# A change to a kernel

A Trainium2 kernel in Tile. Each change is traced through the code before it is run; then its result is given, and at the end why.

## The inputs

From the reference program:

~~~python
D_MODEL = 1024
BATCH = 1
SEQ = 1024
DEPTH = 2
PLE_DIM = 256
N_EVEN = (DEPTH + 1) // 2
N_ODD = DEPTH // 2
S5_WIDTH = D_MODEL // 2
S5_GROUP = 16
S5_GROUPS = S5_WIDTH // S5_GROUP
S5_STATE = 64
SB_HEAD_DIM = 64
SB_HEADS = (D_MODEL // 2) // SB_HEAD_DIM
SB_WIDTH = SB_HEADS * SB_HEAD_DIM
MIX_WIDTH = S5_WIDTH + SB_WIDTH
IN_WIDTH = S5_WIDTH + 3 * SB_WIDTH
Q_BLOCK = 128
POOL_WINDOWS = (2, 4, 8, 16)
POOL_GROUP = D_MODEL // len(POOL_WINDOWS)
D_FF = 4 * D_MODEL
EPS = 1e-6
DT_MIN = 1e-3
DT_MAX = 1e-1
kernel_name = "hybrid_s5_stickbreak_pool_trunk"
_first_inputs = setup_inputs
_narrow_inputs = setup_inputs
~~~

The reference program's inputs, by name, type and shape:

~~~text
x: float32 [1, 1024, 1024]
p: float32 [2, 1, 1024, 256]
ln_mix_even: float32 [1, 1024]
w_in_even: float32 [1, 1024, 2048]
s5_lambda_re: float32 [1, 32, 64]
s5_lambda_im: float32 [1, 32, 64]
s5_log_dt: float32 [1, 32]
s5_b_re: float32 [1, 32, 64, 16]
s5_b_im: float32 [1, 32, 64, 16]
s5_c_re: float32 [1, 32, 16, 64]
s5_c_im: float32 [1, 32, 16, 64]
s5_d: float32 [1, 512]
s5_w_glu: float32 [1, 512, 512]
sb_q_gain: float32 [1, 64]
sb_k_gain: float32 [1, 64]
w_out_even: float32 [1, 1024, 1024]
ln_mix_odd: float32 [1, 1024]
pool_w: float32 [1, 4, 256, 256]
pool_scale: float32 [1, 1024]
ln_mlp: float32 [2, 1024]
w_mlp_up: float32 [2, 1024, 4096]
w_mlp_down: float32 [2, 4096, 1024]
ln_ple: float32 [2, 1024]
w_ple_gate: float32 [2, 1024, 1024]
w_ple_up: float32 [2, 256, 1024]
~~~

## The kernel

This version passes the check below. Parts that the changes do not touch are left out, as marked.

~~~python
import itertools
import math
from contextlib import ExitStack
import numpy as np
import concourse.bass as bass
import concourse.tile as tile
from concourse import mybir
from concourse.masks import make_identity
F32 = mybir.dt.float32
F32R = mybir.dt.float32r
BF16 = mybir.dt.bfloat16
I32 = mybir.dt.int32
AF = mybir.ActivationFunctionType
ALU = mybir.AluOpType
PSUM = bass.MemoryType.PSUM
P = 128
SEQ = 1024
HT = 512
EPS = 1e-6
LN2_HI = 0.693359375
LN2_LO = -2.12194440e-4
PIO2_1 = 1.5703125
PIO2_2 = 4.837512969970703125e-4
PIO2_3 = 7.549789948768648e-8
MAGIC = 12582912.0
NEG = -1.0e30
CST, CST_N = {}, 0
# ... lines 28 to 30 left out
GAIN_N = 62
G_EVEN, G_ODD, G_POOL, G_MLP, G_PLE = 0, 8, 16, (24, 32), (40, 48)
class Kern:
    def __init__(self, ctx, tc, A):
        self.tc, self.nc, self.A = tc, tc.nc, A
        self.sb = ctx.enter_context(tc.tile_pool(name="sb", bufs=1))
        self.hi = ctx.enter_context(tc.tile_pool(name="hi", bufs=1))
        self.ps = ctx.enter_context(tc.tile_pool(name="ps", bufs=1, space=PSUM))
        self.bufs = dict(t2=3, acc=2, u=26, at=8, wq=4, r0=1, r1=1, wr=2, wh=8, mm=2, z=2, b=2, av=1, st=1)
        self.n = 0
    def t(self, shape, tag, dt=F32, name=None, bufs=None):
        self.n += 1
        if bufs is None:
            bufs = self.bufs.get(tag, 1)
        pool = self.sb if tag in ("u", "at", "wh") else self.hi
        return pool.tile(shape, dt, tag=tag, name=f"{name or tag}_{self.n}", bufs=bufs)
    def u(self, shape, name, dt=F32):
        return self.t(shape, "u", dt, name)
    def a(self, shape, name, dt=F32):
        return self.t(shape, "at", dt, name)
    def p(self, shape, tag, dt=F32):
        self.n += 1
        return self.ps.tile(shape, dt, tag=tag, name=f"{tag}_{self.n}", bufs=self.bufs[tag])
    def const(self, shape, name, dt=F32):
        return self.hi.tile(shape, dt, tag="c_" + name, name=name, bufs=1)
    def consts(self):
        nc, A, v = self.nc, self.A, self.nc.vector
# ... lines 58 to 76 left out
    def s5_block(self):
        self.blk = [[self.t([P, 1024], "wh", name="s5blk"), 0] for _ in range(4)]
    def s5t(self, shape, dt=F32):
        n = int(np.prod(shape[1:]))
        b = next(b for b in self.blk if b[1] + n <= 1024)
        ap = b[0][0:shape[0], b[1]:b[1] + n]
        b[1] += n
        if dt != F32:
            ap = ap.bitcast(dt)
        if len(shape) > 2:
            names = "abcd"[:len(shape) - 1]
            ap = ap.rearrange(f"p ({' '.join(names)}) -> p {' '.join(names)}", **dict(zip(names, shape[1:])))
        return ap
    def s5_small(self, name):
        if name not in self.small:
            self.small[name] = self.s5t([P, 16])
        return self.small[name]
# ... lines 94 to 113 left out
        k, r, r2, ps, pc, m, m1 = (self.s5_small(f"sc{i}") for i in range(7))
# ... lines 115 to 145 left out
    def s5_params(self):
        nc, A = self.nc, self.A
# ... lines 148 to 166 left out
        S = self.s5_small
# ... lines 168 to 178 left out
        AR, AI = AR2[:, :, 0, :], AI2[:, :, 0, :]
# ... lines 180 to 276 left out
        for lo in (0, 4):
# ... lines 278 to 285 left out
    def s5_pass(self, gt):
# ... lines 287 to 289 left out
        Y = self.Y[gt]
# ... lines 291 to 318 left out
        M = self.a([P, 8, P], "M")
# ... lines 320 to 325 left out
        VT = self.t([P, 8, P], "wq", name="VT")
# ... lines 327 to 341 left out
        U = self.a([P, 8, P], "U")
        for hb in range(2):
            pt = self.p([P, 4, P], "z")
            for i in range(4):
                nc.tensor.transpose(pt[:, i], uT[:, 4 * hb + i].rearrange("p r h -> p (r h)"), self.ident)
            nc.scalar.copy(out=U[:, 4 * hb:4 * hb + 4], in_=pt)
        yield
        co, si = tab[:, 0], tab[:, 1]
        V = []
        for ri in range(2):
            pv = self.p([P, 4, P], "z")
            for gl in range(8):
                m, g2 = gl // 2, gl % 2
                nc.tensor.matmul(pv[64 * g2:64 * g2 + 64, m], VT[:, 2 * m + ri, 64 * g2:64 * g2 + 64], U[:, gl],
                                 start=True, stop=True)
            V.append(pv)
        yield
        tt = lambda e, o, a, b, op: e.tensor_tensor(out=o, in0=a, in1=b, op=op)
        W, S = (self.t([P, 2, 4, P], "wq", name=nm) for nm in "WS")
        for ri in range(2):
# ... lines 362 to 365 left out
            for m in range(4):
                v.tensor_tensor_scan(out=S[:, ri, m], data0=self.mag8[:, 4 * gt + m:4 * gt + m + 1].to_broadcast([P, P]),
                                     data1=a[:, m], initial=0.0, op0=ALU.mult, op1=ALU.add)
            yield
        X = self.a([P, 2, 4, P], "X")
# ... lines 371 to 379 left out
        py = [self.p([P, 4, P], "z") for _ in range(2)]
# ... lines 381 to 390 left out
            nc.scalar.copy(out=yT[:, :, g2::2, :].rearrange("p t g h -> p g t h"),
                           in_=py[g2].rearrange("p g (t h) -> p g t h", h=16))
        yield
        for hb in range(2):
            pt = self.p([P, 4, P], "z")
            for i in range(4):
                nc.tensor.transpose(pt[:, i], yT[:, 4 * hb + i].rearrange("p g h -> p (g h)"), self.ident)
            self.last_y = nc.scalar.copy(out=Y[:, 4 * hb:4 * hb + 4, :], in_=pt)
        yield
    def split(self, src, hi, lo, hi_eng="a", lo_eng="v"):
        nc = self.nc
        if hi_eng == "a":
            nc.scalar.copy(out=hi, in_=src)
        else:
            nc.vector.tensor_copy(out=hi, in_=src)
        e = nc.vector if lo_eng == "v" else nc.gpsimd
        e.tensor_tensor(out=lo, in0=src, in1=hi.bitcast(F32), op=ALU.subtract)
    def act(self, K, name, tag="u"):
        out = []
        for k in range(0, K, 2):
            tg = tag if isinstance(tag, str) else tag[k // 2]
            hi, lo = (self.t([P, 2, HT], tg, F32R, name + e) for e in "hl")
            out += [(hi[:, i, :], lo[:, i, :]) for i in range(2)]
        return out
    def wload(self, src, K, tags=("wr", "wh"), hi_eng="a"):
        raw = self.t([P, 1024], tags[0], name="wr")
        hi, lo = (self.t([P, 1024], tags[1], F32R, name="w") for _ in range(2))
        self.nc.sync.dma_start(out=raw, in_=src)
        self.split(raw, hi, lo, hi_eng)
        return tuple(t.rearrange("p (k n) -> p k n", k=K) for t in (hi, lo))
    def gemm(self, ps, w, m, x, first=True, last=True, turn=0, going=False):
        K = len(x)
        cs = slice(m * P, (m + 1) * P)
        for n in range(K):
            k = (n + turn) % K
            (wh, wl), (xh, xl) = (w[0][:, k, cs], w[1][:, k, cs]), x[k]
            for i, (a, b) in enumerate(((wh, xh), (wl, xh), (wh, xl))):
                self.nc.tensor.matmul(ps, a, b, start=(first and n == 0 and i == 0),
                                      stop=(last and n == K - 1 and i == 2), skip_group_check=going)
    def gemm_wide(self, ps, w, x):
        for k in range(8):
            xh, xl = x[k]
            for i in range(3):
                for p, (wh, wl) in zip(ps, w):
                    a, b = ((wh, xh), (wl, xh), (wh, xl))[i]
                    self.nc.tensor.matmul(p, a[:, k], b, start=(k == 0 and i == 0), stop=(k == 7 and i == 2))
    def norm_add(self, hf, x, add_eng):
        nc = self.nc
        if self.acc[hf] is None:
            self.acc[hf] = self.t([P, HT], "acc")
            nc.scalar.activation(out=self.acc[hf], in_=x, func=AF.Square)
        else:
            sq = self.t([P, HT], "t2", name="sq")
            nc.scalar.activation(out=sq, in_=x, func=AF.Square)
            e = nc.vector if add_eng == "v" else nc.gpsimd
            e.tensor_tensor(out=self.acc[hf], in0=self.acc[hf], in1=sq, op=ALU.add)
    def rsqrt(self, ps, n, out):
        nc, v = self.nc, self.nc.vector
        a = self.t([P, HT], "t2", name="ra")
        nc.scalar.activation(out=a, in_=ps, func=AF.Ln, bias=self.eps, scale=1.0 / n)
        nc.scalar.activation(out=out, in_=a, func=AF.Exp, scale=-0.5)
        nc.scalar.activation(out=a, in_=out, func=AF.Square)
        v.scalar_tensor_tensor(out=a, in0=ps, scalar=n * EPS, in1=a, op0=ALU.add, op1=ALU.mult)
        v.tensor_scalar(out=a, in0=a, scalar1=-0.5 / n, scalar2=1.5, op0=ALU.mult, op1=ALU.add)
        v.tensor_tensor(out=out, in0=out, in1=a, op=ALU.mult)
    def norm_end(self, hf):
        ps = self.p([P, HT], "st")
        self.nc.tensor.matmul(ps, self.ones, self.acc[hf], start=True, stop=True)
        self.r[hf] = self.t([P, HT], f"r{hf}")
        self.rsqrt(ps, 1024.0, self.r[hf])
    def order(self, ins, after):
        if after is not None:
            self.tc.add_manual_dep(ins.ins, after.ins.name, mybir.DependencyInfo(
                mybir.DependencyClass.NoSync, mybir.DependencyReason.DATA), reason="order")
    def gained(self, x, gcol, hi, lo):
        g = self.gain[:, gcol:gcol + 1]
        self.nc.scalar.activation(out=hi, in_=x, func=AF.Copy, scale=g)
        self.nc.vector.scalar_tensor_tensor(out=lo, in0=x, scalar=g, in1=hi.bitcast(F32), op0=ALU.mult, op1=ALU.subtract)
    def plain(self, hf, k, x, out):
        if self.open[hf] % 8 == 0:
            self.acc[hf] = None
        self.open[hf] += 1
        g = self.gain[:, G_PLE[1] + k:G_PLE[1] + k + 1]
        self.nc.scalar.activation(out=out, in_=x, func=AF.Copy, scale=g)
        self.norm_add(hf, x, "v")
    def final(self, hf, k, x, gcol, add_eng="v", tag="u"):
        if self.open[hf] % 8 == 0:
            self.acc[hf], self.xg[hf] = None, self.act(8, "xg", tag)
        self.open[hf] += 1
        self.gained(x, gcol + k, *self.xg[hf][k])
        self.norm_add(hf, x, add_eng)
    def load_x(self, hf, after=None):
        x = []
        for k in range(0, 8, 2):
            t = self.u([P, 2, HT], "x")
            self.order(self.nc.sync.dma_start(out=t, in_=self.A["x"][hf][:, k:k + 2, :]), after)
            x += [t[:, 0, :], t[:, 1, :]]
        return x
    def proj_u(self):
        nc = self.nc
        self.gain = self.const([P, GAIN_N], "gain")
        nc.sync.dma_start(out=self.gain[:, 0:60], in_=self.A["gain"])
        x = [[self.u([P, 2, HT], "x") for _ in range(4)] for hf in range(2)]
        load = lambda hf, k: nc.sync.dma_start(out=x[hf][k], in_=self.A["x"][hf][:, 2 * k:2 * k + 2, :])
        w = [[self.t([P, 1024], tag, dt) for tag, dt in (("wr", F32), ("at", F32R), ("at", F32R))] for _ in range(2)]
        def wpart(i, b):
            raw, hi, lo = (t[:, b * HT:(b + 1) * HT] for t in w[i])
            nc.sync.dma_start(out=raw, in_=self.A["w_in"][i][:, b * HT:(b + 1) * HT])
            self.split(raw, hi, lo)
        for k in range(4):
            if k == 0:
# ... lines 502 to 506 left out
                continue
            load(0, k)
            for i in range(2):
                self.final(0, 2 * k + i, x[0][k][:, i, :], G_EVEN, "g")
        w = [tuple(t.rearrange("p (k n) -> p k n", k=8) for t in hl[1:]) for hl in w]
        for j in (2, 3):
            w.append(self.wload(self.A["w_in"][j], 8, ("wr", ("at", "wq")[j - 2])))
        self.consts()
        for k in range(4):
            load(1, k)
        ps = [self.p([P, HT], tag) for tag in "zzbb"]
        self.gemm_wide(ps[0:2], w[0:2], self.xg[0])
        self.norm_end(0)
        self.gemm_wide(ps[2:4], w[2:4], self.xg[0])
        for k in range(8):
            self.final(1, k, x[1][k // 2][:, k % 2, :], G_EVEN, "v")
        for j in range(4):
            self.put_u(0, j, ps[j])
        for j in range(4):
            ps = self.p([P, HT], "mm")
            self.gemm(ps, w[j], 0, self.xg[1])
            if j == 0:
                self.norm_end(1)
            self.put_u(1, j, ps)
            yield
    def proj(self, hf, m0, put, ws):
        for j in range(4):
            ps = self.p([P, HT], "mm")
            self.gemm(ps, next(ws), 0, self.xg[hf])
            put(hf, j, ps)
            yield
    def ahead(self, n, loads):
        ready = [load() for load in loads[:n]]
        for i in range(len(loads)):
            yield ready.pop(0)
            if i + n < len(loads):
                ready.append(loads[i + n]())
    def put_u(self, hf, j, ps):
        sp = lambda x: x.rearrange("p (c t) -> p c t", t=8)
        self.nc.vector.tensor_tensor(out=self.Y[j][:, :, 64 * hf:64 * hf + 64].rearrange("p t c -> p c t"),
                                     in0=sp(ps), in1=sp(self.r[hf]), op=ALU.mult)
    def qk_dst(self, which, hf, j):
        return (self.k if which else self.q)[hf][j // 2][:, j % 2, :]
    def put_qk(self, which, hf, j, ps):
        nc, v = self.nc, self.nc.vector
        if j == 0:
            self.sqs = []
# ... lines 554 to 556 left out
        nc.scalar.activation(out=sq, in_=d, func=AF.Square)
        self.sqs.append(sq)
        if j == 3:
            self.st = self.p([P, HT], "st")
            for i, sq in enumerate(self.sqs):
                nc.tensor.matmul(self.st[32 * i:32 * i + 32], self.sel, sq, start=True, stop=True)
        if j == 3:
# ... lines 564 to 566 left out
            nc.scalar.copy(out=hi, in_=r)
            v.scalar_tensor_tensor(out=r4, in0=hi.bitcast(F32), scalar=self.gain[:, 59:60], in1=r, op0=ALU.mult, op1=ALU.subtract)
            for i in range(4):
                pb = self.p([P, HT], "b")
# ... lines 571 to 573 left out
    def put_v(self, hf, j, ps):
        nc = self.nc
        t = self.t([P, HT], "t2", name="vT")
        nc.vector.tensor_tensor(out=t, in0=ps, in1=self.r[hf], op=ALU.mult)
        pt = self.p([P, 4, P], "b")
        for i in range(4):
            nc.tensor.transpose(pt[:, i], t[:, i * P:(i + 1) * P], self.ident)
        nc.scalar.copy(out=self.v[2 * hf + j // 2][:, :, j % 2 * P:j % 2 * P + P], in_=pt)
    def attention(self):
        nc, v = self.nc, self.nc.vector
        self.av = [[], []]
        units = [(hf, pair, i, hs) for hf in range(2) for pair in range(4) for i in range(4)
                 for hs in (((0, 1),), ((0,), (1,)))[hf]]
        state = {}
        banks = itertools.cycle("z"), itertools.cycle(("z", "z", "st"))
        def scores(new):
            hf, pair, i, _ = new[0]
            N = (4 * hf + i + 1) * P
            heads = []
            for unit in new:
                W = len(unit[3]) * N
# ... lines 595 to 613 left out
        def softplus(unit):
            zs, na, rz, N = state[unit]
            nc.scalar.activation(out=na, in_=na, func=AF.Exp)
            nc.scalar.activation(out=na, in_=na, func=AF.Ln, bias=1.0)
            for n in range(len(unit[3])):
                rev = slice((n + 1) * N - 1, n * N - 1 if n else None, -1)
                v.tensor_tensor_scan(out=rz[:, rev], data0=na[:, rev], data1=rz[:, rev], initial=0.0, op0=ALU.add, op1=ALU.add)
        def weights(unit):
            zs, na, rz, N = state[unit]
            v.tensor_tensor(out=zs, in0=zs, in1=rz, op=ALU.subtract)
            nc.scalar.activation(out=zs, in_=zs, func=AF.Exp)
        def turned(unit):
            zs, wT, _, N = state[unit]
            n_all = len(unit[3]) * N // P
            for k0 in range(0, n_all, 4):
                k1 = min(n_all, k0 + 4)
                pt = self.p([P, HT], "b")
                for kb in range(k0, k1):
                    nc.tensor.transpose(pt[:, (kb - k0) * P:(kb - k0 + 1) * P], zs[:, kb * P:(kb + 1) * P], self.ident)
                nc.scalar.copy(out=wT[:, k0 * P:k1 * P], in_=pt[:, 0:(k1 - k0) * P])
        def values(done):
            hf, pair, i, _ = done[0]
            nk = 4 * hf + i + 1
# ... lines 637 to 641 left out
            for kb in range(nk):
                for o in range(2):
                    cs = slice(pair % 2 * P + o * 64, pair % 2 * P + o * 64 + 64)
                    w, at = (wT[0], o * nk + kb) if len(wT) == 1 else (wT[o], kb)
                    nc.tensor.matmul(self.avp[64 * o:64 * o + 64, i * P:(i + 1) * P], self.v[kb // 4 * 2 + pair // 2][:, kb % 4, cs],
                                     w[:, at * P:(at + 1) * P], start=(kb == 0), stop=(kb == nk - 1))
            if i == 3:
                self.split(self.avp, *self.av[hf][pair])
        for n in range(len(units) + 4):
            back = lambda lag: units[n - lag] if 0 <= n - lag < len(units) else (None, None, None, None)
            if back(4)[0] == 0:
                values([back(4)])
# ... lines 654 to 668 left out
    def glu(self):
# ... lines 670 to 675 left out
        yield
        w = [self.wload(self.A["w_glu"][i], 4) for i in range(2)]
        sp = lambda x: x.rearrange("p (t c) -> p t c", t=8)
        e = [self.u([P, 8, P], "e") for _ in range(4)]
        for hf in range(2):
# ... lines 681 to 684 left out
            for m in range(4):
                ps = self.p([P, HT], "mm")
                self.gemm(ps, w[m // 2], m % 2, Yp)
                nc.scalar.activation(out=e[m][:, :, cs], in_=sp(ps), func=AF.Exp, scale=-1.0)
                if hf == 1:
                    nc.scalar.activation(out=e[m], in_=e[m], func=AF.Ln, bias=1.0)
                    nc.scalar.activation(out=e[m], in_=e[m], func=AF.Exp, scale=-1.0)
                    nc.vector.tensor_tensor(out=self.Y[m], in0=self.Y[m], in1=e[m], op=ALU.mult)
                yield
    def out_s5(self, hf, h):
        mix = self.act(4, "mix")
        for m in range(4):
            nat = lambda x: x.rearrange("p (c t) -> p t c", t=8)
            self.split(self.Y[m][:, :, 64 * hf:64 * hf + 64], *(nat(x) for x in mix[m]))
        yield from self.w_out(0, hf, mix, h)
    def w_out(self, part, hf, mix, h, tag="wh"):
        for n in range(8):
            if n % 2 == 0:
                w = self.wload(self.A["w_out"][4 * part + n // 2], 4, ("wr", tag))
            ps = self.p([P, HT], "mm")
            self.gemm(ps, w, n % 2, mix)
            self.nc.vector.tensor_tensor(out=h[n], in0=h[n], in1=ps, op=ALU.add)
            if part == 1:
                self.final(hf, n, h[n], G_MLP[0], "v")
            yield
    def mlp(self, i, f, halves, h, tag="at"):
        nc, v = self.nc, self.nc.vector
        load = lambda m: self.wload(self.A["w_up"][i, 4 * f + m], 8)
        n_up = 2 if tag == "wh" else 4
        up = [load(m) for m in range(n_up)]
        hid = {}
        for hf in halves:
            x = self.xg[hf]
            hid[hf] = self.act(4, "hid", tag)
            for m in range(4):
                ps = self.p([P, HT], "mm")
                self.gemm(ps, up[m], 0, x)
                if self.r[hf] is None:
                    self.norm_end(hf)
                hi, lo = hid[hf][m]
                t = self.t([P, HT], "t2", name="relu")
                v.scalar_tensor_tensor(out=t, in0=ps, scalar=0.0, in1=self.r[hf], op0=ALU.max, op1=ALU.mult)
                nc.scalar.activation(out=hi, in_=t, func=AF.Square)
                nc.scalar.activation(out=t, in_=t, func=AF.Square)
                v.tensor_tensor(out=lo, in0=t, in1=hi.bitcast(F32), op=ALU.subtract)
                if m + n_up < 4:
                    up.append(load(m + n_up))
                yield
        dn = None
        for hf in halves:
            for m in range(8):
                ps = self.p([P, HT], "mm")
                if m % 2 == 0:
                    dn = self.wload(self.A["w_down"][i, 4 * f + m // 2], 4)
                self.gemm(ps, dn, m % 2, hid[hf])
                v.tensor_tensor(out=h[hf][m], in0=h[hf][m], in1=ps, op=ALU.add)
                yield
    def order7(self, i, f, nm, h, xq):
        A, H = self.A, {}
        up, down = {}, {}
        for a in range(2):
            for b in range(2):
                if nm == 2:
                    up[a, b] = [A["w_up"][i, 4 * f + 2 * a + b]]
                    down[a, b] = [A["w_down"][i, 4 * f + 2 * b + a]]
                else:
                    up[a, b] = [A["w_up"][i, 4 * f + 4 * a + 2 * b + j] for j in range(2)]
                    down[a, b] = [A["w_down"][i, 4 * f + 4 * b + 2 * j + a] for j in range(2)]
        H = {}
        U = dict(order=(1, 2, 5, 6, 7, 3, 4), src=up, K=4, T=nm, prep=self.prep_x, X=xq, put=self.put_up, H=H, nm=nm)
        D = dict(order=(1, 5, 6, 7, 3, 4, 2), src=down, K=nm, T=4, prep=self.prep_h, H=H, put=self.put_down, h=h, nm=nm)
        return [U, D]
    TAGS7 = {(0, 0): "wq", (0, 1): "u", (1, 0): "wq", (1, 1): "wr"}
    def load7(self, ph, *quads):
        q = ph.setdefault("q", {})
        for ab in quads:
            q[ab] = []
            for src in ph["src"][ab]:
                t = self.t([P, 1024], self.TAGS7[ab], name="q7")
                self.nc.sync.dma_start(out=t, in_=src)
                q[ab].append(t)
    def wsplit7(self, raws):
        out = []
        for x in raws:
            hi, lo = (self.t([P, 1024], "wh", F32R, name="w") for _ in range(2))
            self.split(x, hi, lo)
            out.append((hi, lo))
        return out
    def comb(self, o, a, b, op, eng="v"):
        (self.nc.vector if eng == "v" else self.nc.gpsimd).tensor_tensor(out=o, in0=a, in1=b, op=op)
    def prep_w(self, ph, n):
        q = ph["q"]
        q11, q12, q21, q22 = q[0, 0], q[0, 1], q[1, 0], q[1, 1]
        to, a, b, op = {5: (q21, q21, q22, ALU.add), 6: (q11, q21, q11, ALU.add), 7: (q21, q11, q22, ALU.subtract),
                        3: (q11, q11, q12, ALU.add)}.get(n, ((), (), (), None))
        for z in zip(to, a, b):
            self.comb(*z, op)
        return self.wsplit7({1: q11, 2: q12, 5: q21, 6: q11, 7: q21, 3: q11, 4: q22}[n])
# ... lines 783 to 795 left out
    def pair7(self, nm):
        return tuple(self.t([P, 2, HT], "at", F32R, nm + e) for e in "hl")
    def less(self, o, a, b):
        self.nc.vector.scalar_tensor_tensor(out=o, in0=a, scalar=-1.0, in1=b, op0=ALU.mult, op1=ALU.subtract)
    def prep_x(self, ph, n):
        x11, x21, x22, t2 = ph["X"]
# ... lines 802 to 814 left out
    def prep_x_gate(self, ph, n):
        x11, x21, x22, t2 = ph["X"]
        out = []
        for j in range(2):
            hi, lo = self.pair7("xs")
            if n in (1, 6, 2, 3):
                self.split({1: x11, 6: t2, 2: x21, 3: x22}[n][j], hi, lo)
            else:
                a, b = {5: (x22, t2), 7: (t2, x11), 4: (t2, x21)}[n]
                for e in range(2):
                    t = self.t([P, HT], "t2", name="xt")
                    self.comb(t, a[j][:, e, :], b[j][:, e, :], ALU.subtract)
                    self.split(t, hi[:, e, :], lo[:, e, :])
            out += [(hi[:, e, :], lo[:, e, :]) for e in range(2)]
        return out
    def prep_h(self, ph, n):
        H = ph["H"]
        h11, h12, h21, h22 = (H.get(ab) for ab in ((0, 0), (0, 1), (1, 0), (1, 1)))
        src = {1: h11, 5: h11, 6: h11, 2: h21, 7: h12, 3: h22, 4: h11}[n]
        out = []
        for j in range(ph["nm"] // 2):
            if n in (5, 7):
                a, b = {5: (h11, h12), 7: (h22, h12)}[n]
                self.comb(src[j], a[j], b[j], ALU.subtract)
            elif n in (6, 4):
                self.less(h11[j], h11[j], {6: h22, 4: h21}[n][j])
# ... lines 841 to 844 left out
    def put_up(self, ph, n, t, ps):
        nc, v = self.nc, self.nc.vector
        H = ph["H"]
        add = lambda x: v.tensor_tensor(out=x, in0=x, in1=ps, op=ALU.add)
        def tile(a, b):
            if t == 0 and (a, b) not in H:
                H[a, b] = [self.u([P, 2, HT], "H") for _ in range(ph["nm"] // 2)]
            return H[a, b][t // 2][:, t % 2, :]
        def end(x, src, sign):
            nc.scalar.activation(out=x, in_=src, func=AF.Relu, scale=sign)
            nc.scalar.activation(out=x, in_=x, func=AF.Square)
        if n == 1:
            nc.scalar.copy(out=tile(0, 0), in_=ps)
        elif n == 5:
            nc.scalar.copy(out=tile(1, 1), in_=ps)
        elif n == 6:
            nc.scalar.copy(out=tile(0, 1), in_=ps)
        elif n == 4:
            end(tile(1, 0), ps, -1.0)
        else:
            a, b, sign = {2: (0, 0, 1.0), 7: (1, 1, -1.0), 3: (0, 1, 1.0)}[n]
            x = tile(a, b)
            add(x)
            end(x, x, sign)
    def gate(self, ph, n, part, x, bank):
        nc, v = self.nc, self.nc.vector
        H = ph["H"]
        done = {6: (0, 1), 1: (0, 0), 7: (1, 1), 4: (1, 0)}.get(n)
        pu = {}
        def fetch():
            a, hf = done[0], 1 - done[1]
            for src, key, make in ((self.A["w_pu"][1, a], ("w", a), self.u), (self.A["p"][1, hf], ("p", hf), self.a)):
                if self.held.get(key[0], (None,))[0] != key:
                    raw = self.t([P, 1024], "wq", name="pl")
                    nc.sync.dma_start(out=raw, in_=src)
                    hi, lo = (make([P, 1024], "pl", F32R) for _ in range(2))
                    self.split(raw, hi, lo)
                    self.held[key[0]] = key, (hi, lo)
        def embed():
            w, e = (tuple(y.rearrange("p (k n) -> p k n", k=2) for y in self.held[key][1]) for key in "wp")
            for t in range(4):
                pu[t] = bank()
                self.gemm(pu[t], w, t, [tuple(y[:, k, :] for y in e) for k in range(2)])
        def tile(a, b, t):
            if (a, b) not in H:
                H[a, b] = [self.u([P, 2, HT], "H") for _ in range(2)]
            return H[a, b][t // 2][:, t % 2, :]
        def put(t, ps):
# ... lines 893 to 900 left out
            elif n == 6:
                to((1, 1), (1, 1))
                self.comb(tile(0, 1, t), tile(0, 1, t), tile(1, 1, t), ALU.add)
                to((1, 0), (1, 0))
            elif n == 7:
                to((1, 0), (1, 0))
                to((1, 1), (1, 1))
            if done:
                m, hf = 4 * done[0] + t, 1 - done[1]
                y, hk = tile(*done, t), ph["h"][hf][m]
                for cs in (slice(0, HT),) if (n, t) != (4, 3) else (slice(0, 256), slice(256, HT)):
                    tt = lambda o, a, b, op: v.tensor_tensor(out=o[:, cs], in0=a[:, cs], in1=b[:, cs], op=op)
                    if n == 4:
                        tt(y, y, ps, ALU.subtract)
                    tt(y, y, self.r[hf], ALU.mult)
                    nc.scalar.activation(out=y[:, cs], in_=y[:, cs], func=AF.Sigmoid)
                    tt(y, y, pu[t], ALU.mult)
                    if n == 4 and t < 3:
                        self.comb(hk, hk, y, ALU.add)
                    else:
                        tt(hk, hk, y, ALU.add)
                    nc.sync.dma_start(out=self.A["out"][m, :, hf * HT + cs.start:hf * HT + cs.stop], in_=hk[:, cs])
        if done:
            fetch()
        if n == 4:
            embed()
            for t in range(4):
                ps = bank()
                for k in range(4):
                    self.gemm(ps, part(k), t, [x[k]], k == 0, k == 3)
                put(t, ps)
            return
        ps = [bank() for _ in range(4)]
        for k in range(4):
            for t in range(4):
                self.gemm(ps[t], part(k), t, [x[k]], k == 0, k == 3)
        if n == 1:
            self.preload()
            for hf in (0, 1):
                self.norm_end(hf)
        if done:
            embed()
        for t in range(4):
            put(t, ps[t])
    def put_down(self, ph, n, t, ps):
        hA, hB = ph["h"]
        x, op = {1: (hB[t], ALU.add), 2: (hB[t], ALU.add), 5: (hA[4 + t], ALU.subtract), 6: (hA[t], ALU.add),
                 7: (hA[4 + t], ALU.subtract), 3: (hA[t], ALU.add), 4: (hB[4 + t], ALU.subtract)}[n]
        self.nc.vector.tensor_tensor(out=x, in0=x, in1=ps, op=op)
    BANKS7 = ("z", "z", "b", "b"), ("mm", "mm", "av", "st")
    FREE7 = {"up": {7: ((0, 0),), 3: ((1, 0), (0, 1)), 4: ((1, 1),)}, "down": {7: ((0, 0),), 3: ((1, 0),), 4: ((1, 1),), 2: ((0, 1),)}}
    def seven(self, phases, after=lambda ph, n: None):
        jobs = [(p, n) for p in range(len(phases)) for n in phases[p]["order"]]
        turn = itertools.count()
        chain = {}
        def prep(p, n):
            ph = phases[p]
            x = ph["prep"](ph, n)
            w = ph.get("prep_w", self.prep_w)(ph, n)
            if "gate" not in ph and p + 1 < len(phases):
                self.load7(phases[p + 1], *self.FREE7["up" if ph["order"][1] == 2 else "down"].get(n, ()))
            return w, x
        def banks(p, n, T):
            which = {1: 0, 6: 0, 7: 0, 4: 0, 5: 1, 3: 1, 2: 2}[n]
            if n in (1, 5, 2):
                tags = self.BANKS7[(p + min(which, 1)) % 2]
                chain[which] = [self.p([P, HT], tag) for tag in (tags[2:] if T == 2 and n == 2 else tags[:T])]
            return chain[which]
        ready = prep(*jobs[0])
        for at, (p, n) in enumerate(jobs):
            (w, x), ph = ready, phases[p]
            if at + 1 < len(jobs):
                ready = prep(*jobs[at + 1])
            kk = ph["K"] // len(w)
            views = [tuple(y.rearrange("p (k n) -> p k n", k=kk) for y in hl) for hl in w]
            part = lambda k: tuple(y[:, k % kk:k % kk + 1, :] for y in views[k // kk])
            if "gate" in ph:
                tags = sum(self.BANKS7, ())
                ph["gate"](ph, n, part, x, lambda: self.p([P, HT], tags[next(turn) % 8]))
            else:
                for t, ps in enumerate(banks(p, n, ph["T"])):
                    for k in range(ph["K"]):
                        self.gemm(ps, part(k), t, [x[k]], k == 0 and n in (1, 5, 2), k == ph["K"] - 1, going=True)
                    ph["put"](ph, n, t, ps)
            after(p, n)
            yield
    def mlp_rest(self, i, h, xq):
        hA, hB = h
        phases = self.phases
        for f, nm in ((1, 2), (4, 4), (6, 4)):
            phases += self.order7(i, f, nm, h, xq)
        def after(p, n):
            if p != mark:
# ... lines 994 to 1006 left out
        def last(n):
            if n not in (7, 3, 4, 2):
                return
            hf, k0, which = {7: (0, 4, 2), 3: (0, 0, 3), 4: (1, 4, 1), 2: (1, 0, 0)}[n]
            gx[which] = [self.u([P, 2, HT], "X") for _ in range(2)]
            for t in range(4):
                self.plain(hf, k0 + t, h[hf][k0 + t], gx[which][t // 2][:, t % 2, :])
            if n == 2:
                for a, b, c in zip(gx[3], gx[2], gx[0]):
                    self.comb(a, b, a, ALU.subtract)
                    self.comb(a, a, c, ALU.add)
        gx = [None] * 4
        mark = len(phases) - 1
        if i == 1:
            phases.append(dict(src={(a, b): [self.A["w_gate"][1, 4 * a + 2 * b + j] for j in range(2)]
                                    for a in range(2) for b in range(2)},
                               order=(3, 2, 1, 5, 6, 7, 4), K=4, T=4, prep=self.prep_x_gate, prep_w=self.prep_w_gate, X=gx, gate=self.gate, H={},
                               nm=4, h=h))
        yield from self.seven(phases, after)
    def raws(self, hf):
        x = []
        for k in range(0, 8, 2):
            t = self.u([P, 2, HT], "X")
            for e in range(2):
                hi, lo = self.xg[hf][k + e]
                self.comb(t[:, e, :], hi.bitcast(F32), lo.bitcast(F32), ALU.add)
            self.comb(t, t, self.r[hf].unsqueeze(1).to_broadcast([P, 2, HT]), ALU.mult)
            x.append(t)
        return x[:2], x[2:]
    def mlp_all(self, i, h):
        solo = self.mlp(i, 0, (1,), h)
        xq = []
        self.phases = self.order7(i, 2, 4, h, xq)
        self.load7(self.phases[0], (0, 0), (1, 0))
        x12, x22 = self.raws(0)
        self.load7(self.phases[0], (0, 1))
        run(steps(solo, 4))
        x11, x21 = self.raws(1)
        for a, b, c in zip(x12, x22, x11):
            self.comb(a, a, b, ALU.subtract)
            self.comb(a, a, c, ALU.subtract)
        xq += [x11, x21, x22, x12]
        run(steps(solo, 4))
        run(solo)
        self.load7(self.phases[0], (1, 1))
        run(self.mlp_rest(i, h, xq))
    def ple_load(self, i):
        load = lambda tag, src: (self.t([P, 1024], tag, name="pl"), src)
        self.early = [load("wq", self.A["p"][i, 0]), load("wq", self.A["w_pu"][i, 0]), load("wq", self.A["w_gate"][i, 0]),
                      load("wq", self.A["p"][i, 1])]
        for t, src in self.early:
            self.nc.sync.dma_start(out=t, in_=src)
    def ple_split(self):
        out = []
        for (raw, _), tag in zip(self.early, ("at", "wh", "wh", "at")):
            hi, lo = (self.t([P, 1024], tag, F32R, name="pl") for _ in range(2))
            self.split(raw, hi, lo)
            out.append((hi, lo))
        for hf in range(2):
            self.pt[hf] = [tuple(x[:, k * HT:(k + 1) * HT] for x in out[3 * hf]) for k in range(2)]
        v = lambda hl, K: tuple(t.rearrange("p (k n) -> p k n", k=K) for t in hl)
        self.early = v(out[1], 2), v(out[2], 8)
    def ple(self, i, halves, h):
        nc, v = self.nc, self.nc.vector
        A = self.A
        jobs = [(m, hf) for m in range(8) for hf in halves]
        early, self.early = self.early or (None, None), None
        wu = {0: early[0] or self.wload(A["w_pu"][i, 0], 2)}
        w = {0: early[1] or self.wload(A["w_gate"][i, 0], 8)}
        ups, depth, x = [], 4, list(self.xg)
        def up(at):
            if at < len(jobs):
                m, hf = jobs[at]
                if m // 4 not in wu:
                    wu[1] = self.wload(A["w_pu"][i, 1], 2)
                ups.append(self.p([P, HT], "zb"[at // 2 % 2]))
                self.gemm(ups[at], wu[m // 4], m % 4, self.pt[hf])
        for at in range(depth):
            up(at)
        for at, (m, hf) in enumerate(jobs):
            if m + 1 not in w and m < 7:
                w[m + 1] = self.wload(A["w_gate"][i, m + 1], 8)
            hk = h[hf][m]
            ps = self.p([P, HT], "mm")
            self.gemm(ps, w[m], 0, x[hf], turn=4)
            if self.r[hf] is None:
                self.preload()
                self.norm_end(hf)
            sg = self.t([P, HT], "t2", name="sg")
            v.tensor_tensor(out=sg, in0=ps, in1=self.r[hf], op=ALU.mult)
            self.last_act = nc.scalar.activation(out=sg, in_=sg, func=AF.Sigmoid)
            v.tensor_tensor(out=sg, in0=sg, in1=ups[at], op=ALU.mult)
            v.tensor_tensor(out=hk, in0=hk, in1=sg, op=ALU.add)
            up(at + depth)
            if i == 1:
                nc.sync.dma_start(out=A["out"][m, :, hf * HT:(hf + 1) * HT], in_=hk)
            else:
                self.final(hf, m, hk, G_ODD, "v", ("at", "at", "u", "u"))
            yield
        for hf in halves:
            self.r[hf] = None
    def pool(self, hf, h):
        nc, v, g = self.nc, self.nc.vector, self.nc.gpsimd
        xg = self.xg[hf]
        self.preload()
        add = lambda e, o, a, b: e.tensor_tensor(out=o, in0=a, in1=b, op=ALU.add)
        win = {}
        def start(m):
            gi = m // 2
            ps = self.p([P, HT], "av")
            if m % 4 == 0:
                self.pw = self.wload(self.A["pool_w"][m // 4], 4)
            wt = [t[:, 2 * (gi % 2):2 * (gi % 2) + 2] for t in self.pw]
            self.gemm(ps, wt, m % 2, xg[2 * gi:2 * gi + 2])
            if m == 0:
                self.norm_end(hf)
            z, nx = (self.t([P, 16 + HT], "wq", name=nm) for nm in ("pz", "win"))
            if hf == 0:
                g.memset(z[:, 0:16], 0.0)
            else:
                nc.scalar.copy(out=z[:, 0:16], in_=self.halo[:, m, :])
            v.scalar_tensor_tensor(out=z[:, 16:], in0=ps, scalar=self.gain[:, G_POOL + m:G_POOL + m + 1], in1=self.r[hf],
                                   op0=ALU.mult, op1=ALU.mult)
            if gi == 0:
                add(v, nx[:, 16:], z[:, 16:], z[:, 15:15 + HT])
            else:
                w = 2 << gi
                first = 0.0
                if hf == 1:
                    first = self.tail[:, m:m + 1]
                v.tensor_tensor_scan(out=nx[:, 16:], data0=z[:, 16:], data1=z[:, 16 - w:16 + HT - w], initial=first,
                                     op0=ALU.add, op1=ALU.subtract)
            if hf == 0:
                nc.scalar.copy(out=self.halo[:, m, :], in_=z[:, HT:])
                if gi:
                    nc.scalar.copy(out=self.tail[:, m:m + 1], in_=nx[:, 15 + HT:])
            v.tensor_tensor(out=h[m], in0=h[m], in1=z[:, 16:], op=ALU.subtract)
            win[m] = nx, z
        def finish(m):
            gi = m // 2
            cur, _ = win.pop(m)
            if hf == 0:
                v.tensor_tensor(out=cur[:, 16:32], in0=cur[:, 16:32], in1=self.corr[:, gi, :], op=ALU.mult)
            v.scalar_tensor_tensor(out=h[m], in0=cur[:, 16:], scalar=0.5 / (1 << gi), in1=h[m], op0=ALU.mult, op1=ALU.add)
            self.final(hf, m, h[m], G_MLP[1])
        start(0)
        for m in range(8):
            if m < 7:
                start(m + 1)
            finish(m)
            yield
        self.r[hf] = None
    def preload(self):
        load = lambda: self.nc.scalar.preload_act_table_set("natural_log_exp_and_others")
        if self.last_act is None:
            return load()
        with self.tc.issue_after(self.last_act.ins):
            load()
    def build(self):
        nc, v = self.nc, self.nc.vector
        self.acc, self.av, self.pair_end, self.last_act = {}, {}, {}, None
        self.open, self.held = [0, 0], {}
        self.xg, self.r, self.pt = [None, None], [None, None], [None, None]
        self.preload()
        self.Y = [self.u([P, 8, P], "Y") for _ in range(4)]
        s5 = chain(self.s5_params(), *(self.s5_pass(gt) for gt in range(4)))
        self.k, self.q, self.v = [[], []], [[], []], []
        ws = self.ahead(2, [lambda c=c: self.wload(self.A["w_in"][c], 8) for _ in range(2)
                            for c in (8, 9, 10, 11, 12, 13, 14, 15, 4, 5, 6, 7)])
        def kvq(hf):
            self.k[hf] = [self.u([P, 2, HT], "k") for _ in range(2)]
            yield from self.proj(hf, 8, lambda *a: self.put_qk(1, *a), ws)
            self.v += [self.u([P, 4, 2 * P], "v") for _ in range(2)]
            yield from self.proj(hf, 12, self.put_v, ws)
            self.q[hf] = [self.u([P, 2, HT], "q") for _ in range(2)]
            yield from self.proj(hf, 4, lambda *a: self.put_qk(0, *a), ws)
        att = self.attention()
        h = [None, None]
        kv = chain(self.proj_u(), kvq(0), kvq(1))
        weave(steps(kv, 20), s5, 2.6)
        run(s5)
        weave(kv, att, 4.05)
        self.r = [None, None]
        weave(self.glu(), att, 3.08)
        run(steps(att, 10))
        for hf in range(2):
            h[hf] = self.load_x(hf)
            weave(self.out_s5(hf, h[hf]), att, 0.97)
        weave(self.w_out(1, 0, self.av[0], h[0]), att, 6.3)
        solo = self.mlp(0, 0, (0,), h, "wh")
        weave(steps(solo, 9), att, 5.94)
        run(att)
        run(self.w_out(1, 1, self.av[1], h[1], "wq"))
        run(solo)
        self.mlp_all(0, h)
        self.halo = self.ident.rearrange("p (m t) -> p m t", t=16)
        self.tail = self.identb.bitcast(F32)[:, 0:8]
        self.corr = self.maskb.bitcast(F32).rearrange("p (g t) -> p g t", t=16)
        nc.sync.dma_start(out=self.maskb.bitcast(F32), in_=self.A["corr"])
        run(self.ple(0, (0,), h))
        ple_b = self.ple(0, (1,), h)
        run(steps(ple_b, 1))
        pool = self.pool(0, h[0])
        weave(ple_b, pool, 1.5)
        run(pool)
        solo = self.mlp(1, 0, (0,), h, "at")
        run(steps(solo, 1))
        pool = self.pool(1, h[1])
        weave(solo, pool, 0.71)
        run(pool)
        self.mlp_all(1, h)
def chain(*gens):
    for gen in gens:
        yield from gen
def steps(gen, n):
    for _ in range(n):
        yield next(gen)
def run(gen):
    for _ in gen:
        pass
def weaving(main, bg, rate):
    due = 0.0
    for at in main:
        due += rate
        while due >= 1.0:
            next(bg, None)
            due -= 1.0
        yield at
def weave(main, bg, rate):
    run(weaving(main, bg, rate))
def _layout(inp):
    f = {k: np.asarray(a) for k, a in inp.items()}
    c = np.ascontiguousarray
    col = lambda a: a.reshape(-1, P).T
    A = {}
    def cols(w, n):
        k = w.shape[0] // P
        return c(w.reshape(k, P, -1, n).transpose(2, 1, 0, 3).reshape(-1, P, k * n))
# ... lines 1245 to 1249 left out
    blocks = lambda w, k, n: w.reshape(-1, k, P, w.shape[1] // n, n).transpose(3, 0, 2, 1, 4).reshape(-1, P, k * n)
    A["w_up"] = np.stack([np.concatenate([blocks(w[:, :512], 8, 128), blocks(w[:, 512:1024], 4, 256), blocks(w[:, 1024:], 2, 512)])
                          for w in f["w_mlp_up"]])
    A["w_down"] = np.stack([np.concatenate([cols(w[:512], 256)] + [cols(b, 512) for b in w[512:].reshape(14, 256, 1024)])
# ... lines 1254 to 1264 left out
    two = lambda a: np.concatenate([a, a])[:, None]
    A["gain"] = c(np.concatenate(
        [col(f["ln_mix_even"][0]), col(f["ln_mix_odd"][0]), col(f["pool_scale"][0]), col(f["ln_mlp"][0]), col(f["ln_mlp"][1]),
         col(f["ln_ple"][0]), col(f["ln_ple"][1]), two(f["sb_q_gain"][0]), two(f["sb_k_gain"][0]), np.full((P, 1), EPS, np.float32),
# ... lines 1269 to 1288 left out
def kernel(**inputs):
# ... lines 1290 to 1292 left out
    arrays, A = {}, {}
    for name, a in _layout(inputs).items():
        arrays["in_" + name] = a
        A[name] = nc.dram_tensor("in_" + name, a.shape, mybir.dt.from_np(a.dtype), kind="ExternalInput").ap()
    A["out"] = nc.dram_tensor("out_h", (8, P, SEQ), F32, kind="ExternalOutput").ap()
# ... lines 1298 to 1304 left out
~~~

## The check

Each version is built for the chip and then run in the instruction-level simulator with its race detector on. The run must end, and the outputs must be finite and agree with the reference within bounds. A version can fail by a data race, a semaphore race, a deadlock, NaN or inf, wrong values, a read of memory that it has not written, or a refusal by the build. The simulator fills memory that was never written with NaN and refuses most reads of bytes that still belong to an earlier tile. Tile gives a tile its slot at its first write; tiles of one tag take their slots in the order in which the code first writes them, while other ready work may be reordered; a deadlock over slots is found when the kernel is built.

## Change 1, to the kernel above

~~~diff
--- before.py
+++ after.py
@@ -406,10 +406,11 @@
         e = nc.vector if lo_eng == "v" else nc.gpsimd
         e.tensor_tensor(out=lo, in0=src, in1=hi.bitcast(F32), op=ALU.subtract)
     def act(self, K, name, tag="u"):
-        out = []
+        out, self.whole = [], []
         for k in range(0, K, 2):
             tg = tag if isinstance(tag, str) else tag[k // 2]
             hi, lo = (self.t([P, 2, HT], tg, F32R, name + e) for e in "hl")
+            self.whole.append((hi.bitcast(F32), lo.bitcast(F32)))
             out += [(hi[:, i, :], lo[:, i, :]) for i in range(2)]
         return out
     def wload(self, src, K, tags=("wr", "wh"), hi_eng="a"):
@@ -476,6 +477,7 @@
     def final(self, hf, k, x, gcol, add_eng="v", tag="u"):
         if self.open[hf] % 8 == 0:
             self.acc[hf], self.xg[hf] = None, self.act(8, "xg", tag)
+            self.xw[hf] = self.whole
         self.open[hf] += 1
         self.gained(x, gcol + k, *self.xg[hf][k])
         self.norm_add(hf, x, add_eng)
@@ -523,7 +525,7 @@
         for j in range(4):
             self.put_u(0, j, ps[j])
         for j in range(4):
-            ps = self.p([P, HT], "mm")
+            ps = self.p([P, HT], ("mm", "mm", "av", "z")[j])
             self.gemm(ps, w[j], 0, self.xg[1])
             if j == 0:
                 self.norm_end(1)
@@ -707,11 +709,11 @@
             if part == 1:
                 self.final(hf, n, h[n], G_MLP[0], "v")
             yield
-    def mlp(self, i, f, halves, h, tag="at"):
+    def mlp(self, i, f, halves, h, tag="at", up=()):
         nc, v = self.nc, self.nc.vector
         load = lambda m: self.wload(self.A["w_up"][i, 4 * f + m], 8)
         n_up = 2 if tag == "wh" else 4
-        up = [load(m) for m in range(n_up)]
+        up = list(up) + [load(m) for m in range(len(up), n_up)]
         hid = {}
         for hf in halves:
             x = self.xg[hf]
@@ -869,9 +871,10 @@
     def gate(self, ph, n, part, x, bank):
         nc, v = self.nc, self.nc.vector
         H = ph["H"]
-        done = {6: (0, 1), 1: (0, 0), 7: (1, 1), 4: (1, 0)}.get(n)
+        quarters = {6: (0, 1), 1: (0, 0), 7: (1, 1), 4: (1, 0)}
+        done = quarters.get(n)
         pu = {}
-        def fetch():
+        def fetch(done):
             a, hf = done[0], 1 - done[1]
             for src, key, make in ((self.A["w_pu"][1, a], ("w", a), self.u), (self.A["p"][1, hf], ("p", hf), self.a)):
                 if self.held.get(key[0], (None,))[0] != key:
@@ -920,8 +923,8 @@
                     else:
                         tt(hk, hk, y, ALU.add)
                     nc.sync.dma_start(out=self.A["out"][m, :, hf * HT + cs.start:hf * HT + cs.stop], in_=hk[:, cs])
-        if done:
-            fetch()
+        if done or n == 2:
+            fetch(done or quarters[1])
         if n == 4:
             embed()
             for t in range(4):
@@ -1023,25 +1026,36 @@
                                order=(3, 2, 1, 5, 6, 7, 4), K=4, T=4, prep=self.prep_x_gate, prep_w=self.prep_w_gate, X=gx, gate=self.gate, H={},
                                nm=4, h=h))
         yield from self.seven(phases, after)
-    def raws(self, hf):
+    def joined(self, hf):
         x = []
-        for k in range(0, 8, 2):
-            t = self.u([P, 2, HT], "X")
-            for e in range(2):
-                hi, lo = self.xg[hf][k + e]
-                self.comb(t[:, e, :], hi.bitcast(F32), lo.bitcast(F32), ALU.add)
-            self.comb(t, t, self.r[hf].unsqueeze(1).to_broadcast([P, 2, HT]), ALU.mult)
-            x.append(t)
+        for hi, lo in self.xw[hf]:
+            self.comb(lo, hi, lo, ALU.add)
+            self.comb(lo, lo, self.r[hf].unsqueeze(1).to_broadcast([P, 2, HT]), ALU.mult)
+            x.append(lo)
         return x[:2], x[2:]
-    def mlp_all(self, i, h):
-        solo = self.mlp(i, 0, (1,), h)
-        xq = []
-        self.phases = self.order7(i, 2, 4, h, xq)
+    def normed(self, hf, h, gcol):
+        x = [self.u([P, 2, HT], "X") for _ in range(4)]
+        for k in range(8):
+            self.nc.vector.scalar_tensor_tensor(out=x[k // 2][:, k % 2, :], in0=h[k], scalar=self.gain[:, gcol + k:gcol + k + 1],
+                                                in1=self.r[hf], op0=ALU.mult, op1=ALU.mult)
+        return x[:2], x[2:]
+    def first_up(self, i):
+        return [self.wload(self.A["w_up"][i, m], 8) for m in range(2)]
+    def between(self, i, solo):
+        run(steps(solo, 1))
+        self.norm_end(1)
+        up = self.first_up(i)
+        run(solo)
+        return up
+    def mlp_all(self, i, h, up):
+        solo = self.mlp(i, 0, (1,), h, up=up)
+        self.phases = self.order7(i, 2, 4, h, xq := [])
         self.load7(self.phases[0], (0, 0), (1, 0))
-        x12, x22 = self.raws(0)
+        run(steps(solo, 2))
+        x12, x22 = self.joined(0)
         self.load7(self.phases[0], (0, 1))
-        run(steps(solo, 4))
-        x11, x21 = self.raws(1)
+        run(steps(solo, 2))
+        x11, x21 = self.normed(1, h[1], G_MLP[i])
         for a, b, c in zip(x12, x22, x11):
             self.comb(a, a, b, ALU.subtract)
             self.comb(a, a, c, ALU.subtract)
@@ -1166,7 +1180,7 @@
         nc, v = self.nc, self.nc.vector
         self.acc, self.av, self.pair_end, self.last_act = {}, {}, {}, None
         self.open, self.held = [0, 0], {}
-        self.xg, self.r, self.pt = [None, None], [None, None], [None, None]
+        self.xg, self.xw, self.r, self.pt = ([None, None] for _ in range(4))
         self.preload()
         self.Y = [self.u([P, 8, P], "Y") for _ in range(4)]
         s5 = chain(self.s5_params(), *(self.s5_pass(gt) for gt in range(4)))
@@ -1197,8 +1211,7 @@
         weave(steps(solo, 9), att, 5.94)
         run(att)
         run(self.w_out(1, 1, self.av[1], h[1], "wq"))
-        run(solo)
-        self.mlp_all(0, h)
+        self.mlp_all(0, h, self.between(0, solo))
         self.halo = self.ident.rearrange("p (m t) -> p m t", t=16)
         self.tail = self.identb.bitcast(F32)[:, 0:8]
         self.corr = self.maskb.bitcast(F32).rearrange("p (g t) -> p g t", t=16)
@@ -1212,9 +1225,9 @@
         solo = self.mlp(1, 0, (0,), h, "at")
         run(steps(solo, 1))
         pool = self.pool(1, h[1])
-        weave(solo, pool, 0.71)
+        weave(steps(solo, 7), pool, 1.2)
         run(pool)
-        self.mlp_all(1, h)
+        self.mlp_all(1, h, self.between(1, solo))
 def chain(*gens):
     for gen in gens:
         yield from gen
~~~

### Trace

1. The hunks, in the diff's order.
 - `act` records `self.whole`, F32 bitcasts of each hi/lo tile; no new memory.
 - `final` keeps that list as `self.xw[hf]`.
 - `proj_u`: the last four gemms use PSUM tags mm, mm, av, z.
 - `mlp` takes preloaded weights `up` (tags `wr`, `wh`).
 - `gate`: `fetch` gets an argument and runs also at n == 2 (tags `wq`, `u`, `at`).
 - `raws` becomes `joined` (in place in the lo tiles, tag `u`) and `normed` (four new `u` tiles, reads `h` and `r`).
 - `first_up` makes two `wload`s; `between` runs one step of solo, `norm_end(1)`, `first_up`, then the rest of solo.
 - `mlp_all` splits its four steps as 2 + 2.
 - `build`: `xw` is initialised, `between` is called twice, and the last weave takes `steps(solo, 7)` at rate 1.2.

2. `self.xw`. `act` is also called for "hid" and "mix", so could `xw` name the wrong tiles? `self.xw[hf] = self.whole` follows `self.act(8, "xg", tag)` directly, with no yield between. The list holds the four xg pairs. `build` creates `self.xw` before `proj_u` calls `final`. This closes.

3. `proj_u` tags. `self.bufs` holds `av=1` and `z=2`, each tile one [P, 512] F32 bank, so the tag shapes fit. The two z tiles written earlier are read by `put_u(0, j, ps[j])` for j = 0 and 1 ahead of the j = 3 gemm, so a z slot can be released. Nothing here circles within the printed lines.

4. `joined(0)`. It overwrites lo tiles of `xg[0]`. Who still reads them? The readers are the up gemms of the hf 0 solo, all issued by its fourth yield, and `between` exhausts that solo before `mlp_all`. Tile tracks the write-after-read. The operands are SBUF F32 on VectorE, which is legal. `hi + lo` restores the gained value, then `r[0]` multiplies it, as `raws` did.

5. `normed(1)`. Does it read `h[1]` before the down adds change it? `steps(solo, 2)` runs twice, giving four yields, exactly the four up trips. The first `h[hf][m]` add lies past the fourth yield. `r[1]` was written by `norm_end(1)` in `between`; for i = 1, `run(pool)` first resumes the pool generator to its end, which sets `self.r[hf] = None`, and only then does `norm_end(1)` run. In `mlp` the test `if self.r[hf] is None` is then false, so no second call follows. Values hold.

6. `u` slots at that point: `h` 8, lo of `xg[0]` 4 after the hi tiles go, `xg[1]` 8, `load7` (0, 1) 2, `normed` 4. That is 26 of 26, and `xg[1]` is already past its last gemm in code order. It fits.

7. Step counts of solo. It has 4 up yields and 8 down yields, 12 in all. For i = 0, `weave(steps(solo, 9), att, 5.94)` leaves it after down m = 4, and `between` takes the tenth, m = 5. For i = 1, 1 + 7 + 1 = 9 leaves it after m = 4. No generator runs dry inside `steps`.

8. `first_up` and the `wh` tag, i = 1 first. `wh=8`. Here hid has tag "at". After m = 4, the tile pair of the third `dn` load is live (2 slots, still needed at m = 5). `first_up` takes 2 × 2 = 4, giving 6. The load at m = 6 takes 2, giving 8. This fits.

9. The same for i = 0. Here `solo = self.mlp(0, 0, (0,), h, "wh")`, so `hid[hf] = self.act(4, "hid", tag)` places hid in `wh`: two trips of k, hi and lo each, 4 tiles. After m = 5 the `dn` pair of m = 4 is finished. Live: hid 4. `first_up` writes up0 (2) and up1 (2): 8 of 8. Then `run(solo)` reaches m = 6, where `dn = self.wload(...)` needs 2 more `wh` tiles. Can any of the eight be released first?
 - hid: `self.gemm(ps, dn, m % 2, hid[hf])` at m = 6 and 7 reads all four tiles, and both need the new `dn`.
 - up0 and up1: their last readers are the gemms of the second solo, issued from `mlp_all`.

10. Could the scheduler pull the up0 gemm ahead, since it is ready work? It writes a PSUM tile of tag `mm`. Tiles of one tag are first written in code order, and the `mm` tiles of m = 6 and m = 7 come earlier in code. The m = 6 tile is first written by the gemm that needs the new `dn`. The `wh` tag likewise cannot put `dn` ahead of up0 and up1, because `first_up` writes first in code.
 The circle is therefore: `dn` split at m = 6 → a `wh` slot from up0 → the up0 gemm → its `mm` tile after that of m = 6 → the gemm of m = 6 → `dn`. The old order had no such circle, because `run(solo)` ended before `mlp_all` loaded anything. Other `wh` users do not alter the count: `w_out(1, 1, ..., "wq")` places its weights in `wq`, and the s5 blocks belong to a phase long finished.

11. Remaining place: `fetch(quarters[1])` at n = 2. The order is 3, 2, 1, so it brings forward what n = 1 would fetch; the `held` test then skips at n = 1, and `embed` reads the same keys. Peak `u` and `at` use there depends on the left-out `prep_w_gate` and `put`, so it is not totalled.

12. Weighing. The value paths of steps 4 and 5 close. The slot circle of steps 9 and 10 rests on printed counts (8 slots: 4 hid, 4 up, 2 more asked) and on tag order, so it holds on every schedule. The build should find it before anything runs. The forecast is a deadlock over the `wh` slots in the first layer's `between`.

Verdict before the run: it deadlocks (chance of passing: 5 in 100).

### Result

The version deadlocked.

~~~text
DeadlockException: Deadlock detected!
Tile w_918_5303 (needed by I-5306, InstTensorCopy from kernel.py::403) is waiting for a slot of tag 'wh' of pool 'sb' (bufs=8); all of that tag's slots are held by hidh_802_4652, hidh_804_4654, hidl_803_4653, hidl_805_4655, w_911_5290, w_912_5291, w_914_5296, w_915_5297.
Tile wr_928_5349 (needed by I-5352, InstDMACopy from kernel.py::419) is waiting for a slot of tag 'wr' of pool 'hi' (bufs=2); all of that tag's slots are held by wr_917_5302, wr_925_5343.
Tile q7_1035_5937 (needed by I-5938, InstDMACopy from kernel.py::766) is waiting for a slot of tag 'wq' of pool 'hi' (bufs=4); all of that tag's slots are held by q7_921_5335, q7_922_5337, q7_923_5339, q7_924_5341.
If the tiles on a line above must be live at the same time, raise bufs= for their tag or give some of them another tag.
  line 1311, in kernel: with tile.TileContext(nc) as tc:
~~~

## Trying a fix

Steps 9 and 10 found this: w_918 is the m = 6 `dn` hi tile, and the eight `wh` holders are four hid tiles plus w_911, w_912, w_914, w_915 from `first_up`. The layer-0 preload needs another tag; `at` keeps both weights early.

~~~diff
--- before.py
+++ after.py
@@ -1041,5 +1041,5 @@
         return x[:2], x[2:]
     def first_up(self, i):
-        return [self.wload(self.A["w_up"][i, m], 8) for m in range(2)]
+        return [self.wload(self.A["w_up"][i, m], 8, ("wr", ("at", "wh")[i])) for m in range(2)]
     def between(self, i, solo):
         run(steps(solo, 1))
~~~

In layer 0 `wh` then holds four hid tiles and at most two `dn` pairs, 8 of 8. Tag `at` takes four preload tiles and later four hid tiles of the second solo, also 8, provided the attention's tiles there are finished, which is likely after `run(att)` and `w_out`. Layer 1 keeps `wh`, because its hid is in `at`. The earlier gate `fetch` remains a risk hidden so far, as its `u` total rests on left-out lines. Passing is more likely than not. Chance of passing: 80 in 100.

The patched version was refused by the build.

~~~text
DOES NOT COMPILE: [INTERNAL_ERROR] [NCC_INLA001] Unhandled exception with message: === BIR verification failed ===
Reason: Instruction output is consumed by FP32r matmult I-4659 but is not rounded to FP32r
Instruction: I-5419
Opcode: TensorTensor
Instruction Source: (TensorTensor: I-5419)Source Kernel "kernel:"File "kernel.py",line 776
Output index: 0
Argument AP:
Access Pattern: [[1024,128],[1,1024]]
Offset: 0
Memory Location: {xgl_647_3917}@SB<0,102528>(128x4096)#Internal DebugInfo: <xgl_647_3917||[128, 2, 512]>
[cut]
~~~

### A second try, on top of the first

The first fault is gone: no deadlock is reported, and another fault that it hid now shows. The message, cut at its end, names xgl_647_3917, a lo tile that `act` makes in F32R and FP32r matmul I-4659 reads. I-5419 is a TensorTensor from line 776, in `comb`, whose output covers all 1024 elements of that tile. `joined`, added by the change, does that: `self.comb(lo, hi, lo, ALU.add)` and the scaling by `self.r[hf]` write through the F32 bitcast. The verifier asks that what such a matmul consumes be rounded to FP32r; it names this writer although the gemms come earlier in the code. An F32R output would likely round the joined value that must stay full F32. A repair has to supply an F32 tile of its own, as `normed` has.

~~~diff
--- before.py
+++ after.py
@@ -1030,7 +1030,8 @@
         x = []
         for hi, lo in self.xw[hf]:
-            self.comb(lo, hi, lo, ALU.add)
-            self.comb(lo, lo, self.r[hf].unsqueeze(1).to_broadcast([P, 2, HT]), ALU.mult)
-            x.append(lo)
+            t = self.u([P, 2, HT], "X")
+            self.comb(t, hi, lo, ALU.add)
+            self.comb(t, t, self.r[hf].unsqueeze(1).to_broadcast([P, 2, HT]), ALU.mult)
+            x.append(t)
         return x[:2], x[2:]
     def normed(self, hf, h, gcol):
~~~

The F32R tiles are now only read through the bitcast, so the refusal loses its cause. In `u`, `h` 8 and both `xg` 16 leave two slots; each new tile takes one, and its add releases two. Afterwards `h` 8, `xg[1]` 8, joined 4, q7 2 and normed 4 make 26 of 26. No further in-place write of this kind is printed. The simulator has not run yet, so the gate prefetch and the values remain open, but passing is likely. Chance of passing: 85 in 100.

The patched version passed the check.

The pass confirms that both refusals are gone and that the `at` placement fits, though the forecast had guessed there at left-out attention lines; the patched version was not run on a chip. The patch cures both faults. It gives up the in-place reuse in `joined`, and layer 0 takes four `at` slots early. Both weights stay preloaded. That F32R would round the joined value was not tested.

## Why change 1 failed

The check as printed gives the deciding rule: tiles of one tag are first written in code order. A slot frees only after the last use of the tile that holds it. Before the change, `run(solo)` ended before `mlp_all` loaded anything, so no weight of the second solo could stand in front of a `dn` load that the first solo still had to make.

The second refusal has its own rule, given by the build's message: an instruction's output that an FP32r matmul consumes has to be rounded to FP32r. The message sets a later writer of the tile against an earlier matmul, so a view through `bitcast(F32)` does not exempt the write. The old `raws` only read the hi and lo tiles through such views and wrote to new F32 tiles of tag `u`.

On a chip. The build stops while the instructions are being ordered, so no program exists and nothing reaches a chip.

The trace in hindsight. Step 9 decided the first fault with its count, and step 10 closed the circle. Its link through tag `mm` rests on the code-order rule; the message does not print it. Step 4 foresaw the overwrite of the lo tiles but called it legal: the engine may write there, yet the build refused the F32 write into a tile that FP32r matmuls read. Step 6's total of 26 `u` slots also holds for the patched version, where four new tiles stand in place of the four lo tiles. Step 11's `u` and `at` peak rested on the left-out `prep_w_gate` and `put` and was not totalled. The patched version keeps the n == 2 fetch, so that doubt closes for the check.

To carry over. When a change hoists loads of a later stage in front of the rest of a running generator, count the tag's slots at that yield: live tiles, the hoisted tiles, and each load the generator has still to make. If they exceed `bufs`, check whether the hoisted tiles' readers stand behind that load. When a change reuses an F32R tile in place through an F32 view, check whether an FP32r matmul reads that tile, even earlier in the code.
